# A change to a kernel

A Trainium2 kernel in raw Bass. Each change is traced through the code before it is run; then its result is given, and at the end why.

## The inputs

From the reference program:

~~~python
D_MODEL = 1024
BATCH = 1
SEQ = 512
DEPTH = 1
CHUNK = 64
EPS = 1e-6
POOL_WINDOWS = (2, 4, 8, 16)
POOL_WIDTH = D_MODEL
POOL_GROUP = POOL_WIDTH // len(POOL_WINDOWS)
LRU_WIDTH = D_MODEL
LRU_BLOCKS = 16
LRU_BLOCK = LRU_WIDTH // LRU_BLOCKS
CONV_WIDTH = 4
LRU_C = 8.0
SB_HEADS = 8
SB_HEAD_DIM = 128
SB_WIDTH = SB_HEADS * SB_HEAD_DIM
Q_BLOCK = 128
N_BRANCH = 3
IN_COLS = POOL_WIDTH + LRU_WIDTH + 3 * SB_WIDTH + N_BRANCH * D_MODEL
D_FF = ((8 * D_MODEL + 3 * 256 - 1) // (3 * 256)) * 256
DEPTH_2 = 2
ROPE_THETA = 10000.0
NORM_EPS = 1e-6
F32 = jnp.float32
SSM_HEAD_DIM = 64
SSM_HEADS = D_MODEL // SSM_HEAD_DIM
SSM_INNER = SSM_HEADS * SSM_HEAD_DIM
SSM_STATE = 128
SSM_GROUPS = 2
SSM_CONV_CH = SSM_INNER + 2 * SSM_GROUPS * SSM_STATE
DIFF_HEAD_DIM = 64
DIFF_HEADS = D_MODEL // (2 * DIFF_HEAD_DIM)
DIFF_WIDTH = DIFF_HEADS * 2 * DIFF_HEAD_DIM
EVEN_SIZES = (SSM_INNER, SSM_CONV_CH, SSM_HEADS, DIFF_WIDTH, DIFF_WIDTH, DIFF_WIDTH)
S5_WIDTH = D_MODEL // 2
def setup_inputs(seed=0):
    out = dict(first_inputs(seed))
    for name, value in second_inputs(seed + 1).items():
        if name != "x":
            out[name + "_2"] = value
    return out
def setup_inputs(seed=0):
    import zlib
    import numpy as np
    out = dict(_drawn_inputs(seed))
    spreads = {}
    factors = {'norm_mix': 2.905,
     'b_gate': 8.0,
     'b_rg': 8.0,
     'b_ig': 8.0,
     'q_norm': 8.0,
     'k_norm': 8.0,
     'norm_ffn': 3.538,
     'norm_mix_2': 6.0,
     'ev_conv_b_2': 21.839,
     'ev_d_skip_2': 200.0,
     'ev_gate_norm_2': 32.447,
     'ev_subln_2': 36.679,
     'od_lam_re_2': 64.0,
     'od_lam_im_2': 42.28,
     'od_log_step_2': 49.848,
     'od_b_re_2': 60.496,
     'od_b_im_2': 56.696,
     'od_c_re_2': 59.36,
     'od_c_im_2': 57.288,
     'od_d_skip_2': 49.288,
     'od_b_glu_2': 200.0,
     'od_q_norm_2': 47.436,
     'od_kv_norm_2': 47.797,
     'norm_ffn_2': 7.887,
     'norm_final_2': 191.746}
    for name, (base, spread) in spreads.items():
        noise = np.random.default_rng([zlib.crc32(name.encode()), seed]).standard_normal(out[name].shape)
        drawn = base * np.exp(spread * noise) if base else spread * noise
        out[name] = jnp.asarray(drawn.astype(out[name].dtype))
    for name, factor in factors.items():
        out[name] = (out[name] * factor).astype(out[name].dtype)
    return out
~~~

## The kernel

This version passes the check below. Parts that the changes do not touch are left out, as marked.

~~~python
from contextlib import ExitStack
from itertools import chain
import numpy as np
import concourse.bass as bass
from concourse import mybir
F32 = mybir.dt.float32
F32R = mybir.dt.float32r
I32 = mybir.dt.int32
ALU = mybir.AluOpType
ACT = mybir.ActivationFunctionType
AX = mybir.AxisListType
P = 128
S = 512
# ... lines 14 to 24 left out
STAGE = {
# ... lines 26 to 45 left out
def tiles_of(name, first=0, end=None):
    return [(name, t) for t in range(first, STAGE[name][0] if end is None else end)]
# ... lines 48 to 50 left out
ORDER = (
    tiles_of("qk_a") + tiles_of("v_a") + tiles_of("qk_b") + tiles_of("v_b")
    + tiles_of("pool_in") + [tile for t in range(8) for tile in (("lru_in", t), ("pool_mix", t))]
    + gated_order(0) + gated_order(1) + gated_order(2)
    + tiles_of("out1") + tiles_of("up1") + tiles_of("down1")
    + tiles_of("xbc", 0, 2) + tiles_of("dt") + tiles_of("xbc", 2) + tiles_of("z")
# ... lines 57 to 63 stand in the diff
USE = {}
PSIZE, PSTART = [], []
# ... lines 66 to 83 left out
def last_panel(name, t=-1):
    return PARTS[name, t % STAGE[name][0]][-1][0]
def uses_through(bank, name):
    return max(u + 1 for (n, _), uses in USE.items() if n == name for b, u in uses if b == bank)
# ... lines 88 to 100 left out
TAPS = 4
CH = S // TAPS
LATE = [("lam_re", 16), ("lam_im", 16), ("log_step", 16), ("b_re", 256), ("b_im", 256), ("c_re", 256),
        ("c_im", 256), ("time", CH), ("skip", 512)]
LCOL = {}
_at = 0
for _name, _n in LATE:
    LCOL[_name] = (_at, _n)
    _at += _n
NL = _at
# ... lines 111 to 173 left out
        self.eng, self.sem, self.count = eng, sem, 0
# ... lines 175 to 178 left out
def run(fill, n):
    for _ in range(n):
        if next(fill, fill) is fill:
            return
def steps_done(items, pattern, steps):
    ends, at = [], 0
    for s in range(steps):
        at += pattern[s % len(pattern)]
        ends.append(at)
    done, at = {}, 0
    for tile, n in items:
        at += n
        s = 0
        while s < steps and ends[s] < at:
            s += 1
        done.setdefault(s, []).append(tile)
    return done
def build(nc, xt, weights, vectors, late, consts, masks, w_gates, positions, out):
    ctx = ExitStack()
    with ctx:
        def sb(name, shape, dt=F32):
            return ctx.enter_context(nc.sbuf_tensor(name, shape, dt))
        def sem(name):
            return ctx.enter_context(nc.semaphore(name))
# ... lines 203 to 215 left out
        cols = sb("cols", [P, 24])
        RT = cols[:, 0:4]
# ... lines 218 to 222 left out
        H = nc.alloc_sbuf_tensor_at("H", [P, 2, KT, S], F32R, offset=at_h)
# ... lines 224 to 227 left out
        ps = ctx.enter_context(nc.psum_tensor("ps", [P, 8, S], F32))
# ... lines 229 to 231 left out
        def con(name, rows=slice(0, P)):
            at, n = CCOL[name]
            return C_[rows, at:at + n]
# ... lines 235 to 249 left out
        def rounded(at, n=S):
# ... lines 251 to 256 left out
        HX = (lambda k: H[:, 0, k, :]), (lambda k: H[:, 1, k, :])
# ... lines 258 to 312 left out
        UU = area(5120, 16, CH)
        DIRECT = area(7168, 16, TAPS, 32)
        BW_AT = 9216
        BW = area(BW_AT, 2, 16, P)
        CW = area(13312, 2, 16, P)
        C0 = area(17408, 2, 16, 32)
# ... lines 319 to 326 left out
        LATE_ = area(22528, NL)
# ... lines 328 to 333 left out
        KC = (lambda k: rounded(21504 + S * k)), (lambda k: rounded(S * (7 + k)))
# ... lines 335 to 339 left out
        def four(t):
            return t.rearrange("p (q k) -> p q k", q=4)
# ... lines 342 to 350 left out
        S5H = [[h_tile(10 + 2 * i), h_tile(11 + 2 * i)] for i in range(2)]
# ... lines 352 to 358 stand in the diff
            at = LCOL[name][0] + i
            return LATE_[:, at:at + n]
        DTN = small[:, 64:128].rearrange("p (t h) -> p t h", t=ST)
        CN = small[:, 128:192].rearrange("p (t h) -> p t h", t=ST)
# ... lines 363 to 370 left out
        bank_free = [sem(f"bank_free{i}") for i in range(5)]
# ... lines 372 to 400 left out
        s_par, s_parx = sem("params_a"), sem("params_b")
# ... lines 402 to 411 stand in the diff
            sem("s5_zeroed"))
        s_s5b, s_s5c, s_tapped, s_direct, s_h2 = (
            sem("b_spread"), sem("c_spread"), sem("taps_ready"), sem("direct_ready"), sem("states_ready"))
# ... lines 415 to 421 stand in the diff
            return ap.bitcast(F32R)
        FILL_A = [(tile, 8) for tile in tiles_of("qk_b")] + [(tile, 16) for tile in tiles_of("v_b")]
        PATTERN_A = (6,) * 11 + (7, 7, 6, 5, 5)
        DONE_A = steps_done(FILL_A, PATTERN_A, 16)
        FILL_B = ([(tile, 8) for tile in tiles_of("pool_in")]
                  + [item for t in range(8) for item in ((("lru_in", t), 8), (("pool_mix", t), 2))])
        PATTERN_B = (9,) * 16
        DONE_B = steps_done(FILL_B, PATTERN_B, 16)
        def dqkv_items(p):
            name = f"dqk{p}"
            return [((name, 0), 8), ((name, 1), 8), (("rot", 4 * p), 1), ((name, 2), 8), (("rot", 4 * p + 1), 1),
                    ((name, 3), 8), (("rot", 4 * p + 2), 1), (("part", p), 12), (("rot", 4 * p + 3), 1),
# ... lines 434 to 448 stand in the diff
                if p >= NS:
                    sp.wait_ge(gemm_done, p - NS + 1)
# ... lines 451 to 469 left out
        def _(pool):
# ... lines 471 to 481 left out
            pool.wait_ge(gemm_done, last_panel("down2") + 1)
# ... lines 483 to 487 left out
        def _(pe):
            mm_ = nc.tensor.matmul
            def units(tile, x, arrive=None):
                (bank, use), = USE[tile]
                kt = PARTS[tile][-1][1] + PARTS[tile][-1][2]
                if use:
                    pe.wait_ge(bank_free[bank], use)
                for p, k0, n in PARTS[tile]:
                    pe.wait_ge(w_ready[p % NS], p // NS + 1)
                    for k in range(k0, k0 + n):
                        if arrive:
                            pe.wait_ge(arrive[0], arrive[1] + k + 1)
                        c = slice(P * (k - k0), P * (k - k0) + P)
                        wh, wl, xh, xl = w_hi[:, p % NS, c], w_lo[:, p % NS, c], r(x[0](k)), r(x[1](k))
                        mm_(ps[:, bank, :], r(wh), xh, start=(k == 0), stop=False)
                        mm_(ps[:, bank, :], r(wh), xl, start=False, stop=False)
                        mm = mm_(ps[:, bank, :], r(wl), xh, start=False, stop=(k == kt - 1))
                        if k == k0 + n - 1:
                            mm.then_inc(gemm_done, 1)
                        yield
            def token_units(tile, x):
                kt = PARTS[tile][-1][1] + PARTS[tile][-1][2]
                for bank, use in USE[tile]:
                    if use:
                        pe.wait_ge(bank_free[bank], use)
                for q in range(ST):
                    o = ps[:, USE[tile][q // 2][0], 256 * (q % 2):256 * (q % 2) + 256]
                    for p, k0, n in PARTS[tile]:
                        pe.wait_ge(w_ready[p % NS], p // NS + 1)
                        for k in range(k0, k0 + n):
                            c = slice(256 * (k - k0), 256 * (k - k0) + 256)
                            wh, wl = w_hi[:, p % NS, c], w_lo[:, p % NS, c]
                            xh, xl = r(x[0](k)[:, P * q:P * q + P]), r(x[1](k)[:, P * q:P * q + P])
                            mm_(o, xh, r(wh), start=(k == 0), stop=False)
                            mm_(o, xh, r(wl), start=False, stop=False)
                            mm = mm_(o, xl, r(wh), start=False, stop=(k == kt - 1))
                            if q == ST - 1 and k == k0 + n - 1:
                                mm.then_inc(gemm_done, 1)
                            if k % 2:
                                yield
            def tile(name, t, x, arrive=None):
                for _ in units((name, t), x, arrive):
                    pass
# ... lines 531 to 538 left out
            def norm_spread(n, bank=7, rt=RT):
                pe.wait_ge(s_rt, NORM[n] + 1)
                if NORM[n]:
                    pe.wait_ge(s_rr, NORM[n])
                for b in range(ST):
                    mm = mm_(ps[:, bank, P * b:P * b + P], rt[:, b:b + 1].to_broadcast([P, P]), con("ident"),
                             start=True, stop=True)
                mm.then_inc(s_nspread, 1)
# ... lines 547 to 582 left out
            def logits(c):
                n, j = c // 4, 3 - c % 4
                if c < 2:
                    pe.wait_ge(bank_free[2 + c], uses_through(2 + c, "v_a"))
# ... lines 587 to 598 left out
            def attend(half, fill, pattern):
# ... lines 600 to 604 left out
                for c in range(first, end):
# ... lines 606 to 619 left out
                    mm_(bank[:, 0:P], mask("ident"), mask("big_keep"), start=False, stop=True).then_inc(s_aft, 1)
# ... lines 621 to 725 left out
            def rotate(i):
# ... lines 727 to 730 left out
                mm_(ps[:, 2, :], con("rot64"), QD[p][:, n, :], start=True, stop=True).then_inc(s_rot, 1)
# ... lines 732 to 760 left out
            for b in (2, 3):
                pe.wait_ge(bank_free[b], uses_through(b, "z"))
# ... lines 763 to 781 left out
            def scores(c):
# ... lines 783 to 786 left out
                if c >= 1:
                    pe.wait_ge(s_ex, 2 * c)
# ... lines 789 to 792 left out
                for a in range(2):
                    mm_(ps[:, 4 + a, P * i:w], mask("ident"), mask("neg_chunk"), start=False, stop=True
                        ).then_inc(s_sc, 1)
            def value_sums(head):
                pe.wait_ge(s_pt, 4 * head + 4)
                pe.wait_ge(s_vd, head // 2 + 1)
                if head:
                    pe.wait_ge(s_yb, head)
# ... lines 801 to 805 left out
                mm.then_inc(s_dv, 1)
            def square_sum(head):
                pe.wait_ge(s_osq, head + 1)
                pe.wait_ge(s_og, head + 1)
                for b in range(ST):
                    mm = mm_(ps[:, 7, b:b + 1], T[:, 0, P * b:P * b + P], con("ones")[:, 0:1], start=True, stop=True)
                mm.then_inc(s_os, 1)
            def root_spread(head):
                pe.wait_ge(s_or, head + 1)
# ... lines 815 to 817 left out
                mm.then_inc(s_osp, 1)
            def attend_diff(fill):
                scores(0)
                for c in range(32):
# ... lines 822 to 827 left out
                    pe.wait_ge(s_pn, c + 1)
                    if c:
                        pe.wait_ge(s_pt, c)
# ... lines 831 to 833 left out
                    mm.then_inc(s_tr, 1)
# ... lines 835 to 851 left out
            run(fill, 3)
            root_spread(7)
            run(fill, 1000)
            together("out2b", (0, 1), YB, (s_yb, 0))
            for t in range(2, 8):
                tile("out2b", t, YB)
# ... lines 858 to 872 stand in the diff
                if b >= 2:
                    pe.wait_ge(s_s5w, b - 1)
                for q in range(4):
                    n = 4 * b + q
                    mm = nc.tensor.transpose(ps[:, 5 - b % 2, P * q:P * q + P], BW[:, n // 16, n % 16, :], con("ident"))
                mm.then_inc(s_s5t, 1)
            def regroup_in(m):
                pe.wait_ge(s_od, 7 + m)
                if m == 1:
                    pe.wait_ge(s_rr, NORM["ckv"] + 1)
                if m >= 2:
                    pe.wait_ge(s_gs, m - 1)
                for q in range(4):
                    for i in range(TAPS):
                        mm = mm_(ps[32 * i:32 * i + 32, 6 + m % 2, CH * q:CH * q + CH],
# ... lines 888 to 913 stand in the diff
                pe.wait_ge(s_gs, s + 1)
                for c in range(2):
                    for q in range(4):
                        mm = mm_(ps[:, S5_BANKS[s % 2] + c, CH * q:CH * q + CH], BW[:, c, 4 * s + q, :],
                                 UU[:, 4 * s + q, :], start=True, stop=True)
# ... lines 919 to 934 stand in the diff
                    pe.wait_ge(s_rotf, 16 + i)
                    pe.wait_ge(s_qc, 16 + i)
                else:
                    pe.wait_ge(s_od, 6)
                    pe.wait_ge(bank_free[3], uses_through(3, "od_in"))
                mm_(ps[:, 3, :], con("rot32"), QR[:, i - 1, :] if i else OD[:, 9, :], start=True, stop=True
                    ).then_inc(s_rot, 1)
            def regroup(m):
                pe.wait_ge(s_gelu, m + 1)
                if m:
                    pe.wait_ge(s_gs, 4 + m)
                else:
                    pe.wait_ge(s_rotf, 16 + 3)
                for i in range(TAPS):
                    for q in range(4):
# ... lines 950 to 960 stand in the diff
            regroup_in(3)
            rotate_mla(0)
            tile("uq", 1, QC)
            pe.wait_ge(s_gs, 4)
            inputs_of(1)
            tile("uq", 2, QC)
            rotate_mla(1)
            tile("uq", 3, QC)
            rotate_mla(2)
            tile("uq", 4, QC)
            tile("uq", 5, QC)
            pe.wait_ge(s_s5c, 2)
# ... lines 973 to 987 stand in the diff
                pair, i = divmod(s, 4)
                w = P * i + P
# ... lines 990 to 999 stand in the diff
                for a in range(2):
                    h = 2 * pair + a
                    rows = slice(32 * (h % 4), 32 * (h % 4) + 32)
                    mm_(ps[:, banks[a], 0:w], QR[rows, h // 4, P * i:P * i + P], OD[rows, 9, 0:w], start=False, stop=False)
                for a in range(2):
                    mm_(ps[:, banks[a], P * i:w], mask("ident"), mask("neg_chunk"), start=False, stop=True
# ... lines 1006 to 1011 stand in the diff
                        mm = mm_(ps[64 * a:64 * a + 64, 3, P * kb:S], VM[:, kb, 64 * h:64 * h + 64],
# ... lines 1013 to 1020 stand in the diff
                for t in range(8):
# ... lines 1022 to 1039 stand in the diff
                    pe.wait_ge(s_pt, 32 + s)
                if i == 2:
                    if pair:
                        pe.wait_ge(s_og, 8 + pair)
                    else:
                        pe.wait_ge(s_gs, 8)
                for a in range(2):
                    bank, at = turned_bank(s, a)
                    for kb in range(i + 1):
                        mm = nc.tensor.transpose(ps[:, bank, at + P * kb:at + P * kb + P],
                                                 T[:, 2 * (s % 2) + a, P * kb:P * kb + P], con("ident"))
# ... lines 1051 to 1056 stand in the diff
            run(fill, 1000)
            mla_values(3)
# ... lines 1059 to 1065 left out
        def _(act):
# ... lines 1067 to 1069 left out
            def hi_to(end):
                for p in range(state["hi"], min(end, PANELS)):
                    act.wait_ge(w_loaded[p % NS], 16 * (p // NS + 1))
                    nc.scalar.copy(w_hi[:, p % NS, 0:PSIZE[p]], w_raw[:, p % NS, 0:PSIZE[p]]
                                   ).then_inc(w_hi_ready[p % NS], 1)
                state["hi"] = max(state["hi"], end)
            def finished(name, t):
                hi_to(last_panel(name, t) + 4)
                act.wait_ge(gemm_done, last_panel(name, t) + 1)
# ... lines 1079 to 1085 left out
            def root(n, bank=6):
                act.wait_ge(s_ncol, NORM[n] + 1)
                A_(ROOT, ps[:, bank, 0:4], ACT.Sqrt, bias=con("eps"), scale=1.0 / NORMS[NORM[n]][2]).then_inc(s_root, 1)
# ... lines 1089 to 1104 left out
            A_(small[:, 8:16], small[:, 0:8], ACT.Exp, scale=-1.0).then_inc(s_small, 1)
            act.wait_ge(s_con, 16)
            def copy_qk(half, t):
# ... lines 1108 to 1112 left out
                nc.scalar.copy(QK[half][t], ps[:, bank, :]).then_inc(bank_free[bank], 1)
            def head_roots(g):
                act.wait_ge(s_hnq, g + 1)
                link(A_(HM[g % 2], HM[g % 2], ACT.Ln, bias=con("eps"), scale=1.0 / P))
                A_(HM[g % 2], HM[g % 2], ACT.Exp, scale=-0.5).then_inc(s_hnrms, 1)
            def copy_rows(tile, dst, ready, rms=True):
                for q in range(ST):
                    bank = USE[tile][q // 2][0]
                    link(A_(dst(q), ps[:, bank, 256 * (q % 2):256 * (q % 2) + 256], ACT.Copy,
                            scale=RT[:, q:q + 1] if rms else 1.0))
                    if q % 2:
                        act.sem_inc(bank_free[bank], 1)
# ... lines 1125 to 1138 left out
            def log_terms(c):
# ... lines 1140 to 1145 left out
                A_(t, t, ACT.Ln, bias=1.0).then_inc(s_l, 1)
            def attend(half, beside):
# ... lines 1148 to 1150 left out
                for c in range(first, end):
# ... lines 1152 to 1159 left out
                    A_(WT[:, TRIK[j]:TRIK[j] + w], T[:, 2 + c % 2, 0:w], ACT.Exp).then_inc(s_w, 1)
# ... lines 1161 to 1182 left out
            def gate_sigmoid(i, t):
# ... lines 1184 to 1186 left out
                A_(T[:, q, :], T[:, q, :], ACT.Sigmoid, bias=vec("b_gate", 8 * i + t)).then_inc(s_sig, 1)
                hi_to(last_panel(f"gate{i}", t) + 5)
            def lru_acts(j):
# ... lines 1190 to 1203 left out
                for t, q in pair:
                    A_(T[:, 2 + q, :], T[:, 2 + q, :], ACT.Sqrt, scale=-1.0).then_inc(s_lsq, 1)
# ... lines 1206 to 1238 left out
            A_(DT[1][0:80], DT[1][0:80], ACT.Exp, scale=-1.0).then_inc(s_dt1, 1)
# ... lines 1240 to 1248 left out
            for t in range(8):
# ... lines 1250 to 1253 left out
                if t == 3:
                    act.wait_ge(s_ang, 1)
                    link(A_(SIN, ANG, ACT.Sin))
                    A_(COS, ANG, ACT.Sin, scale=0.5).then_inc(s_sin, 1)
# ... lines 1258 to 1261 left out
            def copy_dqkv(tile):
                name, t = tile
                if name in ("rot", "part", "spread"):
# ... lines 1265 to 1270 stand in the diff
                    return
                p = int(name[-1])
                finished(name, t)
                if name == f"dqk{p}":
                    bank = USE[tile][0][0]
                    link(nc.scalar.copy(QD[p][:, t, :], ps[:, bank, :]))
                    act.sem_inc(bank_free[bank], 1)
# ... lines 1278 to 1281 left out
            for s in range(32):
# ... lines 1283 to 1286 left out
                for a in range(2):
                    act.wait_ge(s_seg, 2 * s + a + 1)
                    A_(T[:, 2 * (s % 2) + a, 0:w], ps[:, 4 + a, 0:w], ACT.Exp,
                       bias=CN[:, i, 2 * pair + a:2 * pair + a + 1]).then_inc(s_e, 1)
# ... lines 1291 to 1300 left out
            def exponentials(c):
                w = P * (c % 4) + P
                act.wait_ge(s_mx, c + 1)
                if c >= 2:
                    act.wait_ge(s_tr, c - 1)
                for a in range(2):
                    b = 50 + 4 * (c % 2) + a
                    link(A_(EX[:, 2 * (c % 2) + a, 0:w], ps[:, 4 + a, 0:w], ACT.Exp,
                            scale=0.125, bias=small[:, b:b + 1], accum_out=small[:, b + 2:b + 3]))
                    act.sem_inc(s_ex, 1)
            def head_squares(head):
                act.wait_ge(s_dv, head + 1)
                if head:
                    act.wait_ge(s_os, head)
                link(A_(T[:, 0, :], ps[:, 7, :], ACT.Square))
                act.sem_inc(s_osq, 1)
                if head:
                    act.wait_ge(s_yb, head)
                link(nc.scalar.copy(T[:, 1, :], ps[:, 7, :]))
# ... lines 1320 to 1326 stand in the diff
                for tile in DONE_DIFF.get(c - 1, []):
# ... lines 1328 to 1330 left out
                act.wait_ge(s_tr, c + 1)
                if head >= 2 and i == 0:
                    act.wait_ge(s_dv, head - 1)
                nc.scalar.copy(PTD[:, head % 2, 0:i + 1, P * i:P * i + P],
                               ps[:, 6, 0:P * i + P].rearrange("p (k q) -> p k q", q=P)).then_inc(s_pt, 1)
# ... lines 1336 to 1343 left out
            act.dma_start(LATE_, late).then_inc(s_late, 16)
# ... lines 1345 to 1357 left out
            def sines(s):
# ... lines 1359 to 1363 left out
                A_(cs, cs, ACT.Identity, scale=-2.0, bias=con("ones")[:, 0:1]).then_inc(s_tabx, 1)
# ... lines 1365 to 1373 left out
            spread.then_inc(s_s5c, 1)
# ... lines 1375 to 1382 left out
            spread.then_inc(s_s5c, 1)
            hi_to(last_panel("od_in", 2) + 4)
            act.wait_ge(s_s5c, 2)
            def turns(s):
                for t in range(4 * s, 4 * s + 4):
                    turn = A_(TURNS[s][:, CH * (t % 4):CH * (t % 4) + CH], lvec("time", 0, CH), ACT.Copy,
                              scale=s5[:, 2, t:t + 1])
                turn.then_inc(s_turn, 1)
# ... lines 1391 to 1393 left out
            def copy_in(m):
                act.wait_ge(s_regrouped, m + 1)
                nc.scalar.copy(UU[:, 4 * m:4 * m + 4, :], four(ps[:, 6 + m % 2, :])).then_inc(s_gs, 1)
            def square_od(n, k, t):
                act.wait_ge(s_od, t + 1)
# ... lines 1399 to 1432 stand in the diff
            copy_in(2)
            def latent(name, t):
                bank = USE[name, t][0][0]
                finished(name, t)
                dst = KN[:, t, :] if name == "uk" else QR[:, t, :] if t < 2 else QN[:, t - 2, :]
                link(nc.scalar.copy(dst, ps[:, bank, :]))
# ... lines 1439 to 1448 stand in the diff
            def values(i):
                finished("uv", i)
                copy_rows(("uv", i), lambda q: VM[:, q, 256 * i:256 * i + 256], s_vm, False)
            act.wait_ge(gemm_done, last_panel("od_in") + 1)
            sines(2)
            latent("uq", 0)
            copy_in(3)
            latent("uq", 1)
            sines(3)
# ... lines 1458 to 1473 stand in the diff
                if s >= 2:
                    act.wait_ge(s_tr, 32 + s - 1)
                for a in range(2):
                    b = 50 + 4 * (s % 2) + a
                    link(A_(T[:, 2 * (s % 2) + a, 0:w], ps[:, score_banks(s)[a], 0:w], ACT.Exp, scale=96.0 ** -0.5,
                            bias=small[:, b:b + 1], accum_out=small[:, b + 2:b + 3]))
                    act.sem_inc(s_ex, 1)
# ... lines 1481 to 1486 stand in the diff
                        if t >= 2:
                            act.wait_ge(s_yc, t - 1)
                        link(A_(SG[t % 2], ps[:, bank, :], ACT.Tanh, scale=0.5, bias=HALF_B[:, t:t + 1]))
# ... lines 1490 to 1505 stand in the diff
                for a in range(2):
# ... lines 1507 to 1509 left out
                copied.then_inc(s_pt, 1)
# ... lines 1511 to 1515 left out
        def _(dve):
            link = Link(dve, v_own)
            v = nc.vector
            def done(name, t):
                dve.wait_ge(gemm_done, last_panel(name, t) + 1)
# ... lines 1521 to 1546 left out
            def scaled_out(name, t, dst):
# ... lines 1548 to 1550 left out
                dve.sem_inc(bank_free[bank], 1)
            def add_to_x(name, n, gain):
                for t in range(8):
# ... lines 1554 to 1556 left out
                    dve.sem_inc(bank_free[bank], 1)
# ... lines 1558 to 1620 left out
            def keep(c):
# ... lines 1622 to 1633 left out
                v.tensor_tensor(sp_[:, 0:P], sp_[:, 0:P], con("causal01"), ALU.mult).then_inc(s_sp, 1)
# ... lines 1635 to 1685 left out
            def mixed(t):
# ... lines 1687 to 1689 left out
                dve.sem_inc(bank_free[bank], 1)
# ... lines 1691 to 1727 left out
            def gate_product(i, t):
# ... lines 1729 to 1734 left out
                dve.sem_inc(bank_free[bank], 1)
# ... lines 1736 to 1806 left out
            dve.sem_inc(bank_free[bank_of("dt", 0)], 1)
# ... lines 1808 to 1918 left out
            ropes(DONE_SSM.get(31, []) + DONE_SSM.get(32, []))
            split_y(7)
            def maxima(c):
                w = P * (c % 4) + P
                b = 50 + 4 * (c % 2)
                for a in range(2):
# ... lines 1925 to 1934 stand in the diff
                                            ALU.mult, ALU.mult))
                split(YB, head, T[:, 3, :], s_yb)
            def add_gated(t):
# ... lines 1938 to 1940 left out
                dve.sem_inc(bank_free[bank], 1)
# ... lines 1942 to 1953 left out
            for c in range(32):
# ... lines 1955 to 1958 left out
                dve.wait_ge(s_ex, 2 * c + 2)
                link(v.reciprocal(small[:, b + 2:b + 4], small[:, b + 2:b + 4]))
                link(v.tensor_tensor(small[:, b + 3:b + 4], small[:, b + 3:b + 4], small[:, 62:63], ALU.mult))
                link(v.tensor_scalar(e1, e1, small[:, b + 2:b + 3], None, ALU.mult))
                v.scalar_tensor_tensor(e1, e2, small[:, b + 3:b + 4], e1, ALU.mult, ALU.add).then_inc(s_pn, 1)
# ... lines 1964 to 1976 stand in the diff
            delta, dre, phi, sn, cs, are, aim, t0, t1, den, cre, cim = [s5[:, i] for i in range(12)]
# ... lines 1978 to 2070 left out
            dve.sem_inc(s_s5b, 1)
# ... lines 2072 to 2075 left out
            dve.wait_ge(s_tapped, 1)
# ... lines 2077 to 2114 left out
            def rope_mla(i):
# ... lines 2116 to 2119 left out
                dve.sem_inc(s_rotf, 1)
                link(v.tensor_tensor(x, x, COSM, ALU.mult))
# ... lines 2122 to 2127 stand in the diff
                dve.wait_ge(s_bu, s + 1)
                link(v.tensor_tensor(x_re, b_re, cs_, ALU.mult))
                link(v.tensor_tensor(tmp, b_im, sn_, ALU.mult))
                link(v.tensor_tensor(x_re, x_re, tmp, ALU.add))
                link(v.tensor_tensor(x_im, b_im, cs_, ALU.mult))
# ... lines 2133 to 2143 stand in the diff
                link(v.tensor_tensor(h_re, g_re, cs_, ALU.mult))
                link(v.tensor_tensor(tmp, g_im, sn_, ALU.mult))
                link(v.tensor_tensor(h_re, h_re, tmp, ALU.subtract))
                link(v.tensor_tensor(h_im, g_re, sn_, ALU.mult))
                link(v.tensor_tensor(tmp, g_im, cs_, ALU.mult))
                link(v.tensor_tensor(h_im, h_im, tmp, ALU.add))
                dve.sem_inc(s_h2, 1)
            def split_gelu(m):
                dve.wait_ge(s_gs, 4 + m + 1)
                scaled(YG, m, GS[:, m, :], 2.0, s_yg)
            recurrence(0)
            rope_mla(0)
            rope_mla(1)
# ... lines 2157 to 2162 stand in the diff
                    dve.wait_ge(s_sc, 64 + 2 * s + a + 1)
                    link(v.tensor_reduce(small[:, b + a:b + a + 1], ps[:, score_banks(s)[a], 0:P * (s % 4) + P],
                                         AX.X, ALU.max))
                v.tensor_scalar(small[:, b:b + 2], small[:, b:b + 2], -96.0 ** -0.5, None, ALU.mult).then_inc(s_mx, 1)
            def mla_tile(pair):
                dve.wait_ge(s_dv, 8 + pair + 1)
                split(YD, pair, ps[:, 3, :], s_ym)
                dve.sem_inc(s_og, 1)
# ... lines 2171 to 2174 left out
            def add_s5(t):
                done("out3a", t)
                bank = bank_of("out3a", t)
# ... lines 2178 to 2194 stand in the diff
                b = 50 + 4 * (s % 2)
                dve.wait_ge(s_ex, 64 + 2 * s + 2)
                link(v.reciprocal(small[:, b + 2:b + 4], small[:, b + 2:b + 4]))
                for a in range(2):
# ... lines 2199 to 2211 stand in the diff
            ffn(3, "final", None)
            rms("final")
# ... lines 2214 to 2217 left out
def pack(inputs):
# ... lines 2219 to 2222 left out
    def padded(w, heads, width, at, to=P):
# ... lines 2224 to 2227 left out
    uq = f["od_w_uq_2"][0].reshape(384, 8, 96)
    uq_nope, uq_rope = uq[:, :, :64].reshape(384, 512), uq[:, :, 64:].reshape(384, 256)
    ukv = f["od_w_ukv_2"][0].reshape(256, 8, 128)
    uk = np.ascontiguousarray(ukv[:, :, :64]).reshape(256, 512)
    uv = np.ascontiguousarray(ukv[:, :, 64:]).reshape(256, 512)
# ... lines 2233 to 2258 left out
    for name, t in ORDER:
        cols = STAGE[name][2]
# ... lines 2261 to 2267 left out
        for at in (0, 32, 64):
# ... lines 2269 to 2289 left out
    skip = np.zeros((P, 16, 32), np.float32)
# ... lines 2291 to 2324 left out
~~~

## The check

Each version is built for the chip and then run in the instruction-level simulator with its race detector on. The run must end, and the outputs must be finite and agree with the reference within bounds. A version can fail by a data race, a semaphore race, a deadlock, NaN or inf, wrong values, a read of memory that it has not written, or a refusal by the build. The simulator fills memory that was never written with NaN and refuses most reads of bytes that still belong to an earlier tile.

## Change 1, to the kernel above

~~~diff
--- before.py
+++ after.py
@@ -57,7 +57,8 @@
     + tiles_of("dqk0") + tiles_of("dv0") + tiles_of("dqk1") + tiles_of("dv1")
     + tiles_of("dqk2") + tiles_of("dv2") + tiles_of("dqk3") + tiles_of("dv3")
     + tiles_of("out2a") + tiles_of("out2b") + tiles_of("up2") + tiles_of("down2")
-    + tiles_of("od_in") + tiles_of("uq") + tiles_of("uk") + tiles_of("uv") + tiles_of("glu")
+    + tiles_of("od_in") + tiles_of("uq") + tiles_of("uk", 0, 2) + tiles_of("uv", 0, 1) + tiles_of("uk", 2)
+    + tiles_of("uv", 1) + tiles_of("glu")
     + tiles_of("out3a") + tiles_of("out3b") + tiles_of("up3") + tiles_of("down3")
 )
 PARTS = {}
@@ -352,7 +353,7 @@
         S5T = [h_tile(14), h_tile(15)]
         S5_BANKS = (4, 6)
         def score_banks(s):
-            return (0, 1) if s == 1 else ((4, 5), (2, 7))[s % 2]
+            return ((4, 5), (2, 7))[s % 2]
         def probs_mla(pair, a):
             return H32[:, pair % 2, 4 * a:4 * a + 4, :]
         def lvec(name, i=0, n=1):
@@ -402,10 +403,10 @@
         s_ang, s_sin = sem("angles_ready"), sem("sines_ready")
         s_qc, s_vd, s_rot, s_rotf, s_roped = (sem("qk_copied"), sem("v_copied"), sem("rotated"), sem("rotated_read"),
                                               sem("roped"))
-        s_sc, s_mx, s_ex, s_pn, s_tr, s_pt, s_dv, s_osq, s_os, s_orms, s_or, s_osp, s_og, s_yb = (
+        s_sc, s_mx, s_ex, s_pn, s_tr, s_pt, s_dv, s_osq, s_os, s_or, s_osp, s_og, s_yb = (
             sem("scores_ready"), sem("max_ready"), sem("exp_ready"), sem("probs_ready"), sem("probs_turned"),
-            sem("probs_copied"), sem("dv_ready"), sem("o_squares"), sem("o_sum"), sem("o_rms"),
-            sem("o_reciprocal"), sem("o_spread"), sem("o_copied"), sem("y_diff_ready"))
+            sem("probs_copied"), sem("dv_ready"), sem("o_squares"), sem("o_sum"),
+            sem("o_rms"), sem("o_spread"), sem("o_copied"), sem("y_diff_ready"))
         s_s5p, s_s5a, s_s5t, s_s5w, s_bu, s_buf, s_tab, s_tabx, s_ys, s_s5z = (
             sem("s5_params"), sem("s5_params_act"), sem("s5_turned"), sem("s5_in_weights"), sem("bu_ready"),
             sem("bu_read"), sem("table_angles"), sem("tables_ready"), sem("s5_out_ready"),
@@ -415,7 +416,7 @@
         s_yc = sem("y_s5_ready")
         s_turn, s_gelu, s_regrouped, s_gs = sem("turns_ready"), sem("gelu_ready"), sem("s5_regrouped"), sem("s5_copied")
         s_yg, s_gsig, s_ym, s_mq = sem("glu_in_ready"), sem("glu_gate_ready"), sem("y_odd_ready"), sem("latents_ready")
-        s_vm = sem("v_mla_ready")
+        s_vm, s_kn = sem("v_mla_ready"), sem("k_mla_ready")
         s_fin, s_out = sem("final_ready"), sem("out_stored")
         block = ctx.enter_context(nc.Block())
         def r(ap):
@@ -434,15 +435,16 @@
                     ((f"dv{p}", 0), 4)]
         SSM_FILL = (3, 3, 3, 4)
         DONE_SSM = steps_done(dqkv_items(0) + dqkv_items(1), SSM_FILL, 32)
-        DIFF_FILL = (5,)
+        DIFF_FILL = (12,) + (4, 5, 5, 5) * 7 + (5, 5, 5)
         _items = dqkv_items(2)
         _items.insert(1, (("cols", 0), 0))
         _items.insert(3, (("spread", 0), 0))
         DONE_DIFF = steps_done(_items + dqkv_items(3) + [(tile, 8) for tile in tiles_of("out2a")], DIFF_FILL, 32)
-        MLA_FILL = (0, 0, 0, 4, 4, 4, 4, 0, 4, 4, 4, 4, 4, 4, 4, 4)
+        MLA_FILL = (2, 2, 2, 2, 5, 6, 5, 0, 4, 4, 4, 4, 4, 4, 4, 4)
+        DONE_MLA = steps_done([(("uk", 2), 2), (("uk", 3), 2), (("uv", 1), 4)]
+                              + [(tile, 4) for tile in tiles_of("glu") + tiles_of("out3a")], MLA_FILL, 16)
         def turned_bank(s, a):
             return (6, 256 * a) if s % 4 < 2 else ((6, 3)[a], 0)
-        DONE_MLA = steps_done([(tile, 4) for tile in tiles_of("glu") + tiles_of("out3a")], MLA_FILL, 16)
         @block.sync
         def _(sp):
             def panel(p):
@@ -858,15 +860,23 @@
             ffn(2)
             together("od_in", (0, 1), HX, (s_h, H_BASE["mix3"]))
             norm_cols("mix3")
-            pe.wait_ge(s_s5b, 1)
-            pe.wait_ge(s_s5c, 1)
-            skip = LCOL["skip"][0]
-            mm_(ps[:, 4, :], con("ident", slice(96, 128)), LATE_[96:128, skip:skip + S], start=True, stop=False)
-            for t in range(16):
-                for c in range(2):
-                    mm = mm_(ps[:, 4, 32 * t:32 * t + 32], BW[:, c, t, :], C0[:, c, t, :], start=False,
-                             stop=(t == 15 and c == 1))
-            mm.then_inc(s_tapped, 1)
+            tile("od_in", 2, HX)
+            norm_spread("mix3")
+            def tap_products():
+                pe.wait_ge(s_s5b, 1)
+                pe.wait_ge(s_s5c, 1)
+                skip = LCOL["skip"][0]
+                mm_(ps[:, 4, :], con("ident", slice(96, 128)), LATE_[96:128, skip:skip + S], start=True, stop=False)
+                for t in range(16):
+                    for c in range(2):
+                        mm = mm_(ps[:, 4, 32 * t:32 * t + 32], BW[:, c, t, :], C0[:, c, t, :], start=False,
+                                 stop=(t == 15 and c == 1))
+                    if t == 15:
+                        mm.then_inc(s_tapped, 1)
+                    if t % 2:
+                        yield
+            for _ in zip(units(("od_in", 3), HX), tap_products()):
+                pass
             def turn_b(b):
                 if b == 1:
                     pe.wait_ge(s_direct, 1)
@@ -888,26 +898,25 @@
                                  con("ident")[:, 32 * q:32 * q + 32],
                                  OD[:, m, :].rearrange("p (k i) -> p i k", i=TAPS)[:, i, :], start=True, stop=True)
                 mm.then_inc(s_regrouped, 1)
-            tile("od_in", 2, HX)
-            norm_spread("mix3")
             turn_b(0)
-            tile("od_in", 3, HX)
+            tile("od_in", 4, HX)
             turn_b(1)
             turn_b(2)
             norm_cols("cq")
-            tile("od_in", 4, HX)
+            tile("od_in", 5, HX)
             turn_b(3)
             turn_b(4)
             norm_spread("cq")
-            tile("od_in", 5, HX)
+            tile("od_in", 6, HX)
             turn_b(5)
             turn_b(6)
-            tile("od_in", 6, HX)
+            tile("od_in", 7, HX)
             turn_b(7)
             norm_cols("ckv")
-            tile("od_in", 7, HX)
+            tile("od_in", 8, HX)
             norm_spread("ckv")
             regroup_in(0)
+            regroup_in(1)
             def inputs_of(s):
                 if s >= 2:
                     pe.wait_ge(s_buf, s - 1)
@@ -919,16 +928,19 @@
                 mm.then_inc(s_bu, 1)
             def outputs_of(s):
                 h_re, h_im = S5H[s % 2]
-                if s:
+                bank = 2 if s < 3 else 3
+                if s == 3:
+                    pe.wait_ge(s_gs, 4 + 3)
+                elif s:
                     pe.wait_ge(s_gelu, s)
                 else:
                     pe.wait_ge(bank_free[2], uses_through(2, "od_in"))
                 pe.wait_ge(s_h2, s + 1)
                 for q in range(4):
                     t, at = 4 * s + q, CH * q
-                    mm_(ps[:, 2, at:at + CH], DIRECT[:, t].rearrange("p i c -> p (i c)"), UU[:, t, :], start=True, stop=False)
-                    mm_(ps[:, 2, at + 1:at + CH], CW[:, 0, t, :], h_re[:, at:at + CH - 1], start=False, stop=False)
-                    mm = mm_(ps[:, 2, at + 1:at + CH], CW[:, 1, t, :], h_im[:, at:at + CH - 1], start=False, stop=True)
+                    mm_(ps[:, bank, at:at + CH], DIRECT[:, t].rearrange("p i c -> p (i c)"), UU[:, t, :], start=True, stop=False)
+                    mm_(ps[:, bank, at + 1:at + CH], CW[:, 0, t, :], h_re[:, at:at + CH - 1], start=False, stop=False)
+                    mm = mm_(ps[:, bank, at + 1:at + CH], CW[:, 1, t, :], h_im[:, at:at + CH - 1], start=False, stop=True)
                 mm.then_inc(s_ys, 1)
             def rotate_mla(i):
                 if i:
@@ -950,11 +962,9 @@
                         mm = mm_(ps[32 * q:32 * q + 32, 3, CH * i:CH * i + CH], con("ident")[:, 32 * i:32 * i + 32],
                                  UU[:, 4 * m + q, :], start=True, stop=True)
                 mm.then_inc(s_regrouped, 1)
-            tile("od_in", 8, HX)
-            regroup_in(1)
+            tile("od_in", 9, HX)
             pe.wait_ge(s_s5w, 8)
             inputs_of(0)
-            tile("od_in", 9, HX)
             regroup_in(2)
             pe.wait_ge(s_mq, 3)
             tile("uq", 0, QC)
@@ -973,15 +983,13 @@
             outputs_of(0)
             inputs_of(2)
             pe.wait_ge(s_mq, 5)
-            for t in range(4):
-                tile("uk", t, KC)
+            tile("uk", 0, KC)
+            tile("uk", 1, KC)
+            for _ in token_units(("uv", 0), KC):
+                pass
             outputs_of(1)
             inputs_of(3)
-            for _ in token_units(("uv", 0), KC):
-                pass
             regroup(0)
-            for _ in token_units(("uv", 1), KC):
-                pass
             outputs_of(2)
             regroup(1)
             def mla_scores(s):
@@ -990,10 +998,13 @@
                 banks = score_banks(s)
                 if s >= 2:
                     pe.wait_ge(s_ex, 64 + 2 * s - 2)
+                if s % 4 == 0:
+                    pe.wait_ge(s_kn, pair + 1)
                 if s == 0:
                     pe.wait_ge(s_buf, 3)
-                if s == 3:
-                    pe.wait_ge(s_gelu, 4)
+                if s == 1:
+                    pe.wait_ge(s_buf, 4)
+                    pe.wait_ge(s_gelu, 3)
                 for a in range(2):
                     rows = slice(64 * a, 64 * a + 64)
                     mm_(ps[:, banks[a], 0:w], QN[rows, pair, P * i:P * i + P], KN[rows, pair, 0:w], start=True, stop=False)
@@ -1006,6 +1017,7 @@
                         ).then_inc(s_sc, 1)
             def mla_values(pair):
                 pe.wait_ge(s_pt, 32 + 4 * pair + 4)
+                pe.wait_ge(s_vm, 1 + pair // 2)
                 for kb in range(4):
                     for a in range(2):
                         h = 2 * pair + a
@@ -1013,8 +1025,10 @@
                                  probs_mla(pair, a)[:, kb, P * kb:S], start=(kb == 0), stop=(kb == 3))
                 mm.then_inc(s_dv, 1)
             def fill_mla():
+                for t in (2, 3):
+                    yield from units(("uk", t), KC)
+                yield from token_units(("uv", 1), KC)
                 pe.wait_ge(s_yg, 4)
-                pe.wait_ge(s_ex, 64 + 4)
                 for t in range(4):
                     yield from units(("glu", t), YG)
                 pe.wait_ge(s_yc, 4)
@@ -1022,18 +1036,15 @@
                     yield from units(("out3a", t), YC)
             fill = fill_mla()
             pe.wait_ge(s_roped, 16 + 3)
-            pe.wait_ge(s_vm, 2)
             mla_scores(0)
-            for b in range(2):
-                pe.wait_ge(bank_free[b], uses_through(b, "uv"))
             mla_scores(1)
-            outputs_of(3)
-            regroup(2)
             for s in range(16):
                 pair, i = divmod(s, 4)
                 n = MLA_FILL[s]
                 run(fill, n // 2)
-                if s == 0:
+                if s == 1:
+                    outputs_of(3)
+                if s == 2:
                     regroup(3)
                 pe.wait_ge(s_pn, 32 + s + 1)
                 if s:
@@ -1051,6 +1062,8 @@
                 mm.then_inc(s_tr, 1)
                 if s + 2 < 16:
                     mla_scores(s + 2)
+                if s == 0:
+                    regroup(2)
                 run(fill, n - n // 2)
                 if i == 0 and pair:
                     mla_values(pair - 1)
@@ -1265,6 +1278,7 @@
                     return
                 if name == "cols":
                     root("gate", 7)
+                    nc.scalar.preload_act_table_set("natural_log_exp_and_others")
                     return
                 if name == "out2a":
                     hi_to(last_panel(name, t) + 5)
@@ -1320,7 +1334,8 @@
                 act.sem_inc(s_og, 1)
             def head_root(head):
                 act.wait_ge(s_os, head + 1)
-                A_(cols[:, 12:16], ps[:, 7, 0:4], ACT.Sqrt, bias=con("eps"), scale=1.0 / P).then_inc(s_orms, 1)
+                link(A_(cols[:, 12:16], ps[:, 7, 0:4], ACT.Ln, bias=con("eps"), scale=1.0 / P))
+                A_(cols[:, 12:16], cols[:, 12:16], ACT.Exp, scale=-0.5).then_inc(s_or, 1)
             exponentials(0)
             for c in range(32):
                 head, i = c // 4, c % 4
@@ -1399,34 +1414,33 @@
                 square(n, k, OD[:, 4 + t, :])
             turns(0)
             turns(1)
+            hi_to(last_panel("od_in", 3) + 4)
+            for k in range(3):
+                square_od("cq", k, k)
             copy_b(0)
-            hi_to(last_panel("od_in", 3) + 4)
-            square_od("cq", 0, 0)
-            square_od("cq", 1, 1)
-            square_od("cq", 2, 2)
+            turns(2)
+            hi_to(last_panel("od_in", 4) + 4)
             copy_b(1)
             copy_b(2)
-            hi_to(last_panel("od_in", 4) + 4)
-            turns(2)
+            root("cq")
             turns(3)
-            root("cq")
+            square_od("ckv", 0, 3)
+            hi_to(last_panel("od_in", 5) + 4)
             copy_b(3)
             copy_b(4)
-            square_od("ckv", 0, 3)
-            hi_to(last_panel("od_in", 5) + 4)
             square_od("ckv", 1, 4)
+            hi_to(last_panel("od_in", 6) + 4)
             copy_b(5)
             copy_b(6)
-            hi_to(last_panel("od_in", 6) + 4)
+            hi_to(last_panel("od_in", 7) + 4)
             copy_b(7)
             root("ckv")
             act.wait_ge(s_ang, 2)
             link(A_(SINM, ANGM, ACT.Sin))
             A_(COSM, ANGM, ACT.Sin, scale=0.5).then_inc(s_sin, 1)
             sines(0)
-            hi_to(last_panel("od_in", 7) + 4)
+            hi_to(last_panel("od_in", 8) + 4)
             copy_in(0)
-            hi_to(last_panel("od_in", 8) + 4)
             copy_in(1)
             sines(1)
             hi_to(last_panel("od_in") + 5)
@@ -1439,10 +1453,12 @@
                 act.sem_inc(bank_free[bank], 1)
                 if name == "uq" and t < 2:
                     act.sem_inc(s_qc, 1)
+                if name == "uk":
+                    act.sem_inc(s_kn, 1)
                 hi_to(last_panel(name, t) + 5)
             def gelu(s):
                 act.wait_ge(s_ys, s + 1)
-                A_(UU[:, 4 * s:4 * s + 4, :], four(ps[:, 2, :]), ACT.Gelu_apprx_tanh).then_inc(s_gelu, 1)
+                A_(UU[:, 4 * s:4 * s + 4, :], four(ps[:, 2 if s < 3 else 3, :]), ACT.Gelu_apprx_tanh).then_inc(s_gelu, 1)
             def halve(m):
                 act.wait_ge(s_regrouped, 4 + m + 1)
                 A_(in_time(GS[:, m, :]), by_tap(ps[:, 3, :]), ACT.Copy, scale=0.5).then_inc(s_gs, 1)
@@ -1458,16 +1474,15 @@
             for t in range(2, 6):
                 latent("uq", t)
             gelu(0)
-            for t in range(4):
-                latent("uk", t)
+            latent("uk", 0)
+            latent("uk", 1)
+            values(0)
             gelu(1)
-            values(0)
             halve(0)
-            values(1)
             gelu(2)
             halve(1)
             nc.scalar.preload_act_table_set("exp_and_others")
-            hi_to(last_panel("uv") + 5)
+            hi_to(last_panel("uv", 0) + 5)
             def mla_exponentials(s):
                 w = P * (s % 4) + P
                 act.wait_ge(s_mx, 32 + s + 1)
@@ -1481,6 +1496,10 @@
             def beside_mla(s):
                 for name, t in DONE_MLA.get(s, []):
                     hi_to(last_panel(name, t) + 5)
+                    if name == "uk":
+                        latent(name, t)
+                    if name == "uv":
+                        values(t)
                     if name == "glu":
                         bank = USE[name, t][0][0]
                         finished(name, t)
@@ -1490,16 +1509,17 @@
                         act.sem_inc(bank_free[bank], 1)
                         act.sem_inc(s_gsig, 1)
             mla_exponentials(0)
-            mla_exponentials(1)
-            gelu(3)
-            halve(2)
-            halve(3)
-            nc.scalar.preload_act_table_set("exp_and_others")
             for s in range(16):
                 pair, i = divmod(s, 4)
                 beside_mla(s - 1)
-                if 1 <= s < 15:
+                if s < 15:
                     mla_exponentials(s + 1)
+                if s == 1:
+                    halve(2)
+                    gelu(3)
+                    nc.scalar.preload_act_table_set("exp_and_others")
+                if s == 2:
+                    halve(3)
                 act.wait_ge(s_tr, 32 + s + 1)
                 if pair >= 2 and i == 0:
                     act.wait_ge(s_dv, 8 + pair - 1)
@@ -1925,10 +1945,6 @@
                     dve.wait_ge(s_sc, 2 * c + a + 1)
                     link(v.tensor_reduce(small[:, b + a:b + a + 1], ps[:, 4 + a, 0:w], AX.X, ALU.max))
                 v.tensor_scalar(small[:, b:b + 2], small[:, b:b + 2], -0.125, None, ALU.mult).then_inc(s_mx, 1)
-            def head_recip(head):
-                dve.wait_ge(s_orms, head + 1)
-                link(v.reciprocal(cols[:, 12:16], cols[:, 12:16]))
-                dve.sem_inc(s_or, 1)
             def head_out(head):
                 dve.wait_ge(s_osp, head + 1)
                 link(v.scalar_tensor_tensor(T[:, 3, :], T[:, 1, :], small[:, 63:64], ps[:, 7, :],
@@ -1964,13 +1980,10 @@
                 beside_diff(c - 1)
                 if c < 31:
                     maxima(c + 1)
-                if i == 1 and head:
-                    head_recip(head - 1)
                 if i == 3 and head:
                     head_out(head - 1)
             beside_diff(31)
             dve.wait_ge(s_pn, 32)
-            head_recip(7)
             head_out(7)
             beside_diff(32)
             add_to_x("out2b", "ffn2", lambda k: ("norm_ffn_2", k))
@@ -2122,6 +2135,9 @@
                 link(v.tensor_tensor(x, x, tmp, ALU.add))
                 dve.sem_inc(s_roped, 1)
             def recurrence(s):
+                for _ in recurrence_parts(s):
+                    pass
+            def recurrence_parts(s):
                 (sn_, cs_), (x_re, x_im), (g_re, g_im), tmp = SINES[s], S5X, S5G, S5T[0]
                 b_re, b_im = ps[:, S5_BANKS[s % 2], :], ps[:, S5_BANKS[s % 2] + 1, :]
                 dve.wait_ge(s_tabx, s + 1)
@@ -2133,11 +2149,13 @@
                 link(v.tensor_tensor(tmp, b_re, sn_, ALU.mult))
                 dve.sem_inc(s_buf, 1)
                 link(v.tensor_tensor(x_im, x_im, tmp, ALU.subtract))
+                yield
                 for q in range(4):
                     at = slice(CH * q, CH * q + CH)
                     radius = power[14][:, 4 * s + q:4 * s + q + 1].to_broadcast([P, CH])
                     v.tensor_tensor_scan(g_re[:, at], radius, x_re[:, at], 0.0, ALU.mult, ALU.add)
                     link(v.tensor_tensor_scan(g_im[:, at], radius, x_im[:, at], 0.0, ALU.mult, ALU.add))
+                yield
                 h_re, h_im = S5H[s % 2]
                 if s >= 2:
                     dve.wait_ge(s_ys, s - 1)
@@ -2157,6 +2175,8 @@
             recurrence(1)
             rope_mla(2)
             recurrence(2)
+            last = recurrence_parts(3)
+            run(last, 1)
             def mla_maxima(s):
                 b = 50 + 4 * (s % 2)
                 for a in range(2):
@@ -2178,17 +2198,14 @@
                 link(v.tensor_tensor(X[:, t, :], X[:, t, :], ps[:, bank, :], ALU.add))
                 dve.sem_inc(bank_free[bank], 1)
             def beside_mla(s):
-                for name, t in DONE_MLA.get(s - 2, []):
+                for name, t in DONE_MLA.get(s - 1, []):
                     if name == "glu":
                         glu_out(t)
-                for name, t in DONE_MLA.get(s - 1, []):
                     if name == "out3a":
                         add_s5(t)
             mla_maxima(0)
             mla_maxima(1)
-            recurrence(3)
-            split_gelu(0)
-            split_gelu(1)
+            run(last, 1)
             for s in range(16):
                 pair, i = divmod(s, 4)
                 w = P * i + P
@@ -2199,13 +2216,20 @@
                     t = T[:, 2 * (s % 2) + a, 0:w]
                     scaled_p = v.tensor_scalar(t, t, small[:, b + 2 + a:b + 3 + a], None, ALU.mult)
                 scaled_p.then_inc(s_pn, 1)
-                if s < 2:
-                    split_gelu(2 + s)
+                if s == 2:
+                    split_gelu(2)
+                if s == 3:
+                    split_gelu(3)
                 beside_mla(s)
                 if i == 1 and pair:
                     mla_tile(pair - 1)
                 if s + 2 < 16:
                     mla_maxima(s + 2)
+                if s == 0:
+                    run(last, 1)
+                if s == 1:
+                    split_gelu(0)
+                    split_gelu(1)
             beside_mla(16)
             mla_tile(3)
             add_to_x("out3b", "ffn3", lambda k: ("norm_ffn_2", 8 + k))
~~~

### Trace

1. Hunks in order.
- ORDER: uk 2 and 3 move behind uv 0; panel numbers and USE entries are regenerated.
- `score_banks`: (0, 1) is dropped; step 1 uses banks (2, 7).
- `s_orms` goes; `s_kn` arrives.
- DIFF_FILL, MLA_FILL and DONE_MLA change.
- PE od_in section: tile 2 and `norm_spread("mix3")` precede the tap products; taps interleave with od_in 3; later tiles shift by one.
- `outputs_of(3)` uses bank 3.
- uk 2, 3 and uv 1 become fill; `outputs_of(3)` and `regroup(2)` move inside the loop, and `regroup(3)` moves from s=0 to s=2.
- ACT: table preload, `head_root` by Ln/Exp, reordered copy_b, square and root, `s_kn`, `gelu(3)` and halves inside the loop.
- DVE: `head_recip` goes; `recurrence(3)` is split in three; `split_gelu` moves; glu_out comes one step earlier.

2. Fill counts. The MLA pattern sums to 2·4+5+6+5+0+4·8 = 56. Items are 2+2+4+4·4+8·4 = 56. Ends are 2, 4, 6, 8, 13, 19, 24, 24, 28. So uk2 ends at s=0, uk3 at 1, uv1 at 3, glu0 at 4, glu1 at 5, glu2 and glu3 at 6, out3a0 at 8 and out3a7 at 15. KC has two k tiles, so `units` yields twice; `token_units` yields at odd k for four q, four times. Both increment before the last yield. DIFF_FILL has 1+28+3 = 32 entries and sums to 12+133+15 = 160, as 5·32 did. The PE lines using it are left out.

3. Does the zip lose a tap increment? `units` for od_in 3 yields eight times. `tap_products` yields at t = 1, 3, ..., 15, eight times, and `mm.then_inc(s_tapped, 1)` stands before the yield at t=15. The ninth `next` ends units first. Nothing is lost. Taps use bank 4, where turn_b(1) also writes between od_in tiles.

4. Can moving `norm_spread("mix3")` ahead of taps close a cycle? DVE increments `s_s5b`, then has `dve.wait_ge(s_tapped, 1)`. If `s_rt` for mix3 depended on an instruction behind that wait, PE would hang. Its producer is in left-out lines, so this stays open.

5. ACT reorder. PE gives turn_b(0), od_in 4, turn_b(1) on `s_direct`, then turn_b(2) on `s_s5w` ≥ 1. ACT squares cq after od tiles 0 to 2, then copy_b(0). The squares wait `s_od` 3, fed by od_in 2 ahead of the taps. root("cq") needs norm_cols behind turn_b(2), which needs only copy_b(0). square_od("ckv", 0, 3) needs od_in 3. root("ckv") follows copy_b(7); norm_cols("ckv") needs turn_b(7), thus copy_b(5). regroup_in(1) needs `s_od` 8, from od_in 7, and the ckv read. It stood ahead of od_in 9 before too. No cycle appears in printed lines.

6. `head_root`: Ln is linked, then Exp with scale -0.5 gives (sum/P + eps)^-0.5, what sqrt and reciprocal gave. `s_or` is now ACT's only, and root_spread waits `s_or` ≥ head+1. The Trainium skill's ScalarE page lists a set holding both exp and ln, matching the preload. No printed wait on `s_orms` survives.

7. Bank 2 and bank 7 for scores(1). Writers before: outputs_of(2) in 2, inputs_of(3) in 6 and 7. Readers: gelu(2), increment 3 of `s_gelu`; first part of recurrence(3), increment 4 of `s_buf`. `pe.wait_ge(s_buf, 4)` and `pe.wait_ge(s_gelu, 3)` cover both. DVE issues `run(last, 1)` before `mla_maxima(0)`, so PE's wait cannot circle back through scores. Scores(0) on 4 and 5 waits `s_buf` 3, from recurrence(2).

8. Bank 3. regroup(2) waits `s_gelu` 3 and `s_gs` 6. outputs_of(3) waits `s_gs` 7, halve(2) done. regroup(3) waits `s_gelu` 4 and `s_gs` 7. The transpose at s=2, a=1 goes to bank 3 and waits `s_gs` 8, halve(3) done. Each writer follows its reader; this closes with `pe.wait_ge(s_gs, 8)`.

9. Deadlock in the loop? PE s=0 transposes, scores(2), regroup(2). DVE s=0 does maxima(2), then the last recurrence part and `s_h2` 4. ACT s=1 does exps(2), halve(2), gelu(3). PE s=1 issues outputs_of(3) after halve(2), whose inputs came from PE s=0. ACT s=2 needs `s_mx` 36, maxima(3) at DVE s=1, scores(3) at PE s=1. halve(3) precedes ACT's `s_tr` wait, and PE s=2 issues regroup(3) first. split_gelu(3) at DVE s=3 gives `s_yg` 4, which PE needs at s=4. Glu3 ends at PE s=6, tanh at ACT s=7, glu_out(3) at DVE s=7, and PE asks `s_yc` 4 at s=8. No cycle.

10. uk and uv in the loop. uk3's latent runs at ACT s=2, and uv1's bank wait at PE s=2 comes after PE s=1 finished everything ACT needs. values(1) runs at ACT s=4, before glu0 needs its bank at PE s=4. Scores(8), issued at PE s=6, wait `s_kn` 3; uk2's latent is at ACT s=1. Scores(12) wait 4. mla_values(2) and (3) wait `s_vm` 2. QN for scores(0) is copied before uk 0 on ACT, each copy linked, so `s_kn` 1 covers it.

11. Late recurrence part against probabilities. At s=0 ACT copies into H32[:, 0, 0] and H32[:, 0, 4], columns 0:128, after `s_tr` 33. DVE's third part of recurrence(3) runs after `s_pn` 33 and maxima(2), reading SINES[3] and S5G; nothing orders it with that copy. S5H is h_tile 10 to 13 and S5T 14 and 15. The wait for od_in before sines(2) suggests SINES[2] and [3] lie in H. The SINES and S5G places are left out; a race follows only if one is tile 0 or 4. At s=1 the copy follows `s_pn` 34, after the last part. Pair 1 starts at s=4, after outputs_of(3). So one narrow window is open.

12. KC lives until s=3. KC's low part starts at S·7; YG is written by split_gelu at DVE s=1, while uv1 still reads KC. YG's place is left out. halve(0) formerly wrote GS while uv1 could still be running, so a GS overlap is unlikely.

13. Weighing. Every printed wait balances: counts, banks, semaphore producers. The riskiest new access is outputs_of(3) in bank 3, closed by `pe.wait_ge(s_gs, 4 + 3)`. Open are the H tile window of step 11 and the KC lifetime, either a data race, and after them the mix3 order of step 4, a deadlock. All rest on unseen lines, so the forecast is a pass with reserve.

Verdict before the run: it passes the check (chance of passing: 66 in 100).

### Result

The version passed the check. It also gave the right result on a Trainium2 chip.

## Why change 1 passed

A near version deadlocked:

~~~text
DeadlockException: Deadlock detected!
simulate(): machine quiescent with 18 timeline(s) still parked — deadlock:
  core 0 I-12693: parked on SemWait { wait: SyncWait { sync_type: semaphore, id: 236, ant_name: Some("y_s5_ready"), wait_mode: sem_ge_imm, wait_value: Some(4), wait_reg: None }, receive_overhead_ns: 12 }
  core 0 I-17408: parked on SemWait { wait: SyncWait { sync_type: semaphore, id: 212, ant_name: Some("probs_turned"), wait_mode: sem_ge_imm, wait_value: Some(41), wait_reg: None }, receive_overhead_ns: 4 }
[cut]
~~~

From that version to this one:

~~~diff
--- before.py
+++ after.py
@@ -441,5 +441,5 @@
         _items.insert(3, (("spread", 0), 0))
         DONE_DIFF = steps_done(_items + dqkv_items(3) + [(tile, 8) for tile in tiles_of("out2a")], DIFF_FILL, 32)
-        MLA_FILL = (2, 2, 2, 2, 3, 4, 4, 4, 4, 4, 4, 4, 4, 4, 4, 5)
+        MLA_FILL = (2, 2, 2, 2, 5, 6, 5, 0, 4, 4, 4, 4, 4, 4, 4, 4)
         DONE_MLA = steps_done([(("uk", 2), 2), (("uk", 3), 2), (("uv", 1), 4)]
                               + [(tile, 4) for tile in tiles_of("glu") + tiles_of("out3a")], MLA_FILL, 16)
@@ -2199,8 +2199,7 @@
                 dve.sem_inc(bank_free[bank], 1)
             def beside_mla(s):
-                for name, t in DONE_MLA.get(s - 2, []):
+                for name, t in DONE_MLA.get(s - 1, []):
                     if name == "glu":
                         glu_out(t)
-                for name, t in DONE_MLA.get(s - 1, []):
                     if name == "out3a":
                         add_s5(t)
~~~

The likeliest break was a circular wait through the fill. In `fill_mla`, `pe.wait_ge(s_yc, 4)` stands before the first out3a unit, and `run(fill, n // 2)` runs before PE's transposes of the same step.

In the near version the ends are 2, 4, 6, 8, 11, 15, 19, 23, 27. Step 8 starts at 23. Its first half takes unit 24, the last of glu 3, and with unit 25 meets the `s_yc` wait. DONE_MLA puts glu 3 at step 8, so ACT's tanh for it comes at s=9, after `act.wait_ge(s_tr, 32 + s + 1)` with 41. PE would give 41 only after the `s_yc` wait. The message shows both ends: `y_s5_ready` 4 and `probs_turned` 41. The engines are read from the code; the message names none.

Here the ends are 8, 13, 19, 24, 24. Glu 3 is finished in step 6, step 7 takes no units, ACT's tanh runs at s=7 and `glu_out(3)` at DVE s=7, all before PE asks at s=8.

`MLA_FILL` decides. With the old pattern, the move to `s - 1` alone would leave ACT behind 41; with the new pattern and `s - 2`, no cycle is traced. Both mixes are not run. The rule comes from the code.

The trace in hindsight. Step 9 decided it: its chain "Glu3 ends at PE s=6, tanh at ACT s=7, glu_out(3) at DVE s=7" is exactly what the near version lacked, and step 2's counts (56; 24 at steps 6 and 7) recount correctly. Step 13 ranked bank 3 as the riskiest access, while the near version broke at the fill.

Steps 4, 11 and 12 rested on left-out lines. The pass settles them for the simulator: no deadlock from the mix3 order, and no race reported over the H tiles or KC. The chip run gave the right result, but that alone does not prove the absence of a race.

To carry over. When filler work is spread over a pipelined loop, find the step and half-step in which the filler first meets a wait, and check that every engine feeding that wait can act without a signal the waiting engine gives later in that same step.
